# A change to a kernel

A Trainium2 kernel in raw Bass. Each change is traced through the code before it is run; then its result is given, and at the end why.

## The inputs

From the reference program:

~~~python
D_MODEL = 1024
BATCH = 1
SEQ = 512
DEPTH = 1
HEAD_DIM = 64
DIFF_WIDTH = D_MODEL // 2
NSA_WIDTH = D_MODEL - DIFF_WIDTH
DIFF_HEADS = DIFF_WIDTH // (2 * HEAD_DIM)
DIFF_V_DIM = 2 * HEAD_DIM
NSA_HEADS = NSA_WIDTH // HEAD_DIM
NSA_KV_HEADS = 2
NSA_GROUP = NSA_HEADS // NSA_KV_HEADS
CMP_BLOCK = 32
CMP_STRIDE = 16
CMP_HIDDEN = 2 * HEAD_DIM
SLC_BLOCK = 64
SLC_TOP = 16
WINDOW = 512
Q_BLOCK = 128
N_GROUPS = 8
EXPERTS_PER_GROUP = 8
N_EXPERTS = N_GROUPS * EXPERTS_PER_GROUP
TOP_K = 2
D_EXPERT = D_MODEL // 2
MOE_BLOCK = 128
NEG = -1e30
FORCE_BONUS = 1e4
EPS = 1e-6
IN_SPLITS = (DIFF_HEADS * 2 * HEAD_DIM, DIFF_HEADS * 2 * HEAD_DIM, DIFF_HEADS * DIFF_V_DIM,
             NSA_HEADS * HEAD_DIM) + (NSA_KV_HEADS * HEAD_DIM,) * 6 + (3 * NSA_HEADS,)
IN_COLS = sum(IN_SPLITS)
kernel_name = 'hymba_diffattn_nsa_hiermoe_block'
_drawn_inputs = setup_inputs
def setup_inputs(seed: int = 0) -> dict:
    key = jax.random.key(seed)
    ks = jax.random.split(key, 32)
    f32 = jnp.float32
    L, D = DEPTH, D_MODEL
    def nrm(k, shape, scale):
        return jax.random.normal(k, shape, f32) * scale
    return {
        'x': nrm(ks[0], (BATCH, SEQ, D), 1.0),
        'c': nrm(ks[1], (BATCH, D), 1.0),
        'w_ada': nrm(ks[2], (L, D, 6 * D), 0.5 * D ** -0.5),
        'b_ada': nrm(ks[3], (L, 6 * D), 0.02),
        'g_pre_mix': 1.0 + nrm(ks[4], (L, D), 0.05),
        'g_post_mix': 1.0 + nrm(ks[5], (L, D), 0.05),
        'g_pre_ffn': 1.0 + nrm(ks[6], (L, D), 0.05),
        'g_post_ffn': 1.0 + nrm(ks[7], (L, D), 0.05),
        'w_in': nrm(ks[8], (L, D, IN_COLS), D ** -0.5),
        'lam_q1': nrm(ks[9], (L, HEAD_DIM), 0.1),
        'lam_k1': nrm(ks[10], (L, HEAD_DIM), 0.1),
        'lam_q2': nrm(ks[11], (L, HEAD_DIM), 0.1),
        'lam_k2': nrm(ks[12], (L, HEAD_DIM), 0.1),
        'g_subln': 1.0 + nrm(ks[13], (L, DIFF_V_DIM), 0.05),
        'cmp_pos_k': nrm(ks[14], (L, CMP_BLOCK, HEAD_DIM), 0.1),
        'cmp_pos_v': nrm(ks[15], (L, CMP_BLOCK, HEAD_DIM), 0.1),
        'cmp_w1_k': nrm(ks[16], (L, CMP_BLOCK * HEAD_DIM, CMP_HIDDEN), (CMP_BLOCK * HEAD_DIM) ** -0.5),
        'cmp_w1_v': nrm(ks[17], (L, CMP_BLOCK * HEAD_DIM, CMP_HIDDEN), (CMP_BLOCK * HEAD_DIM) ** -0.5),
        'cmp_w2_k': nrm(ks[18], (L, CMP_HIDDEN, HEAD_DIM), CMP_HIDDEN ** -0.5),
        'cmp_w2_v': nrm(ks[19], (L, CMP_HIDDEN, HEAD_DIM), CMP_HIDDEN ** -0.5),
        'w_out': nrm(ks[20], (L, D, D), D ** -0.5),
        'w_router_grp': nrm(ks[21], (L, D, N_GROUPS), D ** -0.5),
        'b_router_grp': nrm(ks[22], (L, N_GROUPS), 0.01),
        'w_router_exp': nrm(ks[23], (L, D, N_EXPERTS), D ** -0.5),
        'b_router_exp': nrm(ks[24], (L, N_EXPERTS), 0.01),
        'w_exp_gate': nrm(ks[25], (L, N_EXPERTS, D, D_EXPERT), D ** -0.5),
        'w_exp_up': nrm(ks[26], (L, N_EXPERTS, D, D_EXPERT), D ** -0.5),
        'w_exp_down': nrm(ks[27], (L, N_EXPERTS, D_EXPERT, D), D_EXPERT ** -0.5),
    }
def setup_inputs(seed=0):
    import zlib
    import numpy as np
    out = dict(_drawn_inputs(seed))
    spreads = {}
    factors = {'g_post_ffn': 4.106,
     'lam_q1': 6.487,
     'lam_k1': 4.659,
     'cmp_pos_k': 8.0,
     'b_router_exp': 2.929}
    for name, (base, spread) in spreads.items():
        noise = np.random.default_rng([zlib.crc32(name.encode()), seed]).standard_normal(out[name].shape)
        drawn = base * np.exp(spread * noise) if base else spread * noise
        out[name] = jnp.asarray(drawn.astype(out[name].dtype))
    for name, factor in factors.items():
        out[name] = (out[name] * factor).astype(out[name].dtype)
    return out
~~~

## The kernel

This version passes the check below. Parts that the changes do not touch are left out, as marked.

~~~python
from contextlib import ExitStack
import concourse.bass as bass
from concourse import mybir
F32 = mybir.dt.float32
I32 = mybir.dt.int32
ALU = mybir.AluOpType
ACT = mybir.ActivationFunctionType
AX = mybir.AxisListType.X
P = 128
D = 1024
SEQ = 512
DC = D // P
NT = SEQ // P
HD = 64
NJ = 4
# ... lines 16 to 23 left out
EPS = 1e-6
# ... lines 25 to 27 left out
NE = 64
# ... lines 29 to 46 left out
    for name, uses in STEP_USES:
        if not (last and name in ("DQ", "DK", "ADA0", "ADA1")):
            at[name] = u
            u += uses
    return at, u
USE, USES = first_uses(False)
LAST_USE, LAST_USES = first_uses(True)
PRE_USES = 20
ALL_USES = PRE_USES + (NJ - 1) * USES + LAST_USES
PRE_PROJ = 14
NBANK = 4
# ... lines 58 to 64 stand in the diff
def build(nc, x, c, w_ada, b_ada, g_pre_mix, g_post_mix, g_pre_ffn, g_post_ffn, w_in,
          lam_q1, lam_k1, lam_q2, lam_k2, g_subln, cmp_pos_k, cmp_pos_v, cmp_w1_k, cmp_w1_v,
          cmp_w2_k, cmp_w2_v, w_out, w_router_grp, b_router_grp, w_router_exp, b_router_exp,
          w_exp_gate, w_exp_up, w_exp_down, out):
    with ExitStack() as ctx:
        def sb(name, shape, dt=F32):
            return ctx.enter_context(nc.sbuf_tensor(name, shape, dt))
        def sem(name):
            return ctx.enter_context(nc.semaphore(name))
        exp_w = sb("exp_w", [P, 2, 3 * 4096])
        stream = sb("stream", [P, 2, 4096])
        ov = sb("ov", [P, 8, SEQ])
        mods = sb("mods", [P, NJ, D])
        modsf = mods[:, :, :].rearrange("p a b -> p (a b)")
        xs = sb("xs", [P, NT, D])
# ... lines 80 to 93 left out
        small = sb("small", [P, 512])
        bias_r = sb("bias_r", [P, NR])
        w_r = sb("w_r", [P, DC, NR])
        e1 = exp_w[:, 1, :]
        hT = e1[:, 0:4096].rearrange("p (c t) -> p c t", c=DC)
# ... lines 99 to 110 left out
        bc_rows = e1[:, 0:7 * D].rearrange("p (r n) -> p r n", r=7)
        w_kv = exp_w[:, 0, 4096:4096 + DC * N_KV].rearrange("p (c n) -> p c n", c=DC)
        ada_early = [exp_w[:, 0, 0:4096], stream[:, 0, :], stream[:, 1, :],
                     mods[:, :, :].rearrange("p a b -> p (a b)")]
        kslc = sb("kslc", [P, SEQ])
        kwin = sb("kwin", [P, SEQ])
        w_slot = stream[:, 0, :].rearrange("p (c n) -> p c n", c=DC)
        ada_slot = stream[:, 1, :].rearrange("p (c n) -> p c n", c=DC)
        wo = stream[:, :, :].rearrange("p a (c n) -> p (a c) n", c=4)
        cs = small[:, 0:8]
        craw = small[:, 8:16]
        cexp = small[:, 16:24]
        shc = small[:, 24:32]
        scc = small[:, 32:40]
        gpc = small[:, 40:48]
        bsh = small[:, 48:56]
        bsc = small[:, 56:64]
        ssq = small[:, 64:68]
        rstd = small[:, 68:72]
        slope = small[:, 72:75]
        qsc = small[:, 75:78]
        sl_r = small[:, 78:81]
        qs_r = small[:, 81:84]
        mx = small[:, 84:108].rearrange("p (m t) -> p m t", m=6)
        nmx = small[:, 108:132].rearrange("p (m t) -> p m t", m=6)
        lsum = small[:, 132:156].rearrange("p (m t) -> p m t", m=6)
        rl = small[:, 156:180].rearrange("p (m t) -> p m t", m=6)
        gcur = small[:, 180:204].rearrange("p (h b t) -> p h b t", h=2, b=3)
        cmx = small[:, 204:212]
        cl = small[:, 212:220]
        lam2 = small[:, 220:222]
        lame = small[:, 222:224]
        nlam = small[:, 224:225]
        gsub = small[:, 225:226]
        gsub2 = small[:, 227:228]
        lamd = small[:, 228:229]
        ssq2 = small[:, 232:240]
        rstd2 = small[:, 240:248]
# ... lines 149 to 154 stand in the diff
        key8 = small[:, 368:376]
        addr_f = small[:, 376:384]
        addr_i = sb("addr_i", [P, 8], I32)
        val_i = sb("val_i", [P, 8], I32)
        n_over = sb("n_over", [1, 1], I32)
        over_e = sb("over_e", [1, MAX_EXTRA + 1], I32)
        sidx = sb("sidx", [P, NCOL], I32)
        scol = sb("scol", [P, 2], I32)
        ovf = ov[:, :, :].rearrange("p a b -> p (a b)")
        hbuf = qdn[:, :, :].rearrange("p a b -> p (a b)")[:, 0:1536].rearrange("p (b n) -> p b n", b=2)
        sg = [hbuf[:, b, 0:256] for b in range(2)]
        hid = [hbuf[:, b, 256:512] for b in range(2)]
        hidT = [hbuf[:, b, 512:768] for b in range(2)]
        h2 = [ov[:, :, t * P:(t + 1) * P].rearrange("p c q -> p q c") for t in range(NT)]
# ... lines 169 to 171 left out
        h2T = [e1[:, (8 + b) * D:(9 + b) * D].rearrange("p (c t) -> p c t", c=DC) for b in range(2)]
        xT = [modsf[:, b * 512:(b + 1) * 512] for b in range(2)]
# ... lines 174 to 176 left out
        xg = qdn[:, 3, :]
        tmpx = ada_acc[:, :, :].rearrange("p a b -> p (a b)")
        sqj = qdn[:, 0:2, :]
        fsqj = tmpx
        ytok = [streamf[:, t * 2 * D:(t + 1) * 2 * D] for t in range(NT)]
# ... lines 182 to 205 left out
        ps = ctx.enter_context(nc.psum_tensor("ps", [P, 8, 512], F32))
        SB, TB, OD, ON = 0, 4, 6, 7
        y_d = nc.dram_tensor("y_d", (2 * 2 * SEQ, D // 2), F32, kind="Internal").ap()
        list_d = nc.dram_tensor("list_d", (CAP * NCOL, 1), I32, kind="Internal").ap()
        d_x, d_c, d_small, d_kv, d_w1 = sem("d_x"), sem("d_c"), sem("d_small"), sem("d_kv"), sem("d_w1")
        d_nv = sem("d_nv")
        d_ada0, d_ada3, d_win, d_ada = sem("d_ada0"), sem("d_ada3"), sem("d_win"), sem("d_ada")
        d_cols, d_wo, d_bc = sem("d_cols"), sem("d_wo"), sem("d_bc")
        d_gu = [sem("d_gu0"), sem("d_gu1"), sem("d_gu2")]
        d_wd = [sem("d_wd0"), sem("d_wd1")]
        k_ident, k_zero, k_const, k_router = sem("k_ident"), sem("k_zero"), sem("k_const"), sem("k_router")
        v_step, v_loop, p_step = sem("v_step"), sem("v_loop"), sem("p_step")
        cexp_ready, acc_ready, h_ready = sem("cexp_ready"), sem("acc_ready"), sem("h_ready")
        ssq_ready, ms_ready, rt_ready, rstd_ready, xn_ready = (
            sem("ssq_ready"), sem("ms_ready"), sem("rt_ready"), sem("rstd_ready"), sem("xn_ready"))
        cols_ready, gelu_ready, lam_ready, lame_ready, gexp_ready, loop_vars = (
            sem("cols_ready"), sem("gelu_ready"), sem("lam_ready"), sem("lame_ready"), sem("gexp_ready"),
            sem("loop_vars"))
        bank_full, bank_free = sem("bank_full"), sem("bank_free")
        tbank_full, tbank_free = sem("tbank_full"), sem("tbank_free")
        adacc_ready, neg_ready, exp_done, p_ready, values_done = (
# ... lines 227 to 236 stand in the diff
        lists_empty, lists_zeroed, lists_stored, lists_loaded, addr_ready, idx_ready, over_ready = (
            sem("lists_empty"), sem("lists_zeroed"), sem("lists_stored"), sem("lists_loaded"),
            sem("addr_ready"), sem("idx_ready"), sem("over_ready"))
        sel_ready, v_moe = sem("sel_ready"), sem("v_moe")
        y_out = [sem("y_out0"), sem("y_out1")]
        idx_cp, xg_full, xg_ready, xT_full, xT_ready, gu_done, sg_ready, hid_ready, hT_full, hidT_ready, d_done, y_ready = (
            sem("idx_cp"), sem("xg_full"), sem("xg_ready"), sem("xT_full"), sem("xT_ready"), sem("gu_done"),
            sem("sg_ready"), sem("hid_ready"), sem("hT_full"), sem("hidT_ready"), sem("d_done"), sem("y_ready"))
# ... lines 245 to 252 stand in the diff
        gu_rooms = [exp_w[:, 0, 0:8192], exp_w[:, 1, 0:8192], streamf]
        gu_w = [a.rearrange("p (g c n) -> p g c n", g=2, c=DC) for a in gu_rooms]
        dn_w = [exp_w[:, b, 8192:12288].rearrange("p (h j n) -> p h j n", h=2, j=2) for b in range(2)]
        w_in_v = w_in[0].rearrange("(p c) n -> p c n", p=P)
        w_ada_v = w_ada[0].rearrange("(p c) n -> p c n", p=P)
        def xn(t):
            return ovf[:, t * D:(t + 1) * D]
        def one(ap):
            return ap.rearrange("a p n -> (a p) n")
        def load_gu(eng, e, room):
            eng.dma_start(gu_rooms[room][:, 0:4096], one(wg_v[bass.ds(e, 1)])).then_inc(d_gu[room], 16)
# ... lines 264 to 285 left out
        def _(sp):
            sp.dma_start(craw, c.rearrange("a (p n) -> (a p) n", p=P)).then_inc(d_c, 16)
            for i, s in enumerate((d_ada0, d_win, d_ada, d_ada3)):
                if i == 1:
                    sp.dma_start(xs[:, :, :], x[0].rearrange("(t p) n -> p t n", p=P)).then_inc(d_x, 16)
                sp.dma_start(ada_early[i].rearrange("p (c n) -> p c n", c=DC),
# ... lines 292 to 299 left out
            def load_ada(h, half, used):
                sp.wait_ge(adacc_ready, used + AHEAD)
                sp.dma_start(ada_slot, w_ada_v[:, :, bass.ds(h * 512 + (2 * D + half * 512), 512)]).then_inc(d_ada, 16)
# ... lines 303 to 306 left out
            with sp.Fori(0, NJ - 2) as j:
# ... lines 308 to 324 left out
            for i, v in enumerate((b_ada[0:1, 2 * D:3 * D], b_ada[0:1, 3 * D:4 * D], b_ada[0:1, 4 * D:5 * D],
                                   b_ada[0:1, 5 * D:6 * D], g_post_mix, g_pre_ffn, g_post_ffn)):
                sp.dma_start(bc_rows[:, i, :], v.to_broadcast([P, D])).then_inc(d_bc, 16)
            sp.wait_ge(mods_ready, 4)
            load_gu(sp, 1, 1)
            sp.wait_ge(mix_full, NT)
            load_gu(sp, 2, 2)
            sp.wait_ge(rout_full, NT)
# ... lines 333 to 348 left out
            with sp.Fori(0, (NE - 6) // 2) as g:
# ... lines 350 to 366 left out
            with sp.Fori(1, MAX_EXTRA) as k:
# ... lines 368 to 371 left out
            for t in range(NT):
                for kk in range(2):
                    r0 = 2 * (kk * SEQ + t * P)
                    sp.dma_start(ytok[t][:, kk * D:(kk + 1) * D],
                                 y_d[r0:r0 + 2 * P, :].rearrange("(p h) n -> p (h n)", h=2)).then_inc(y_back[t], 16)
            for t in range(NT):
                sp.wait_ge(o_ready, t + 1)
                sp.dma_start(out[0, t * P:(t + 1) * P, :], xs[:, t, :]).then_inc(stored, 16)
            sp.wait_ge(stored, 16 * NT)
        @block.gpsimd
        def _(pool):
            steps = [0]
            def step(ins):
                steps[0] += 1
                ins.then_inc(p_step, 1)
                pool.wait_ge(p_step, steps[0])
# ... lines 388 to 395 left out
                            (bias_r[:, NG:NR], b_router_exp.to_broadcast([P, NE]))]
            assert len(small_loads) == N_SMALL
            step(pool.memset(ident[:, :], 0.0))
            pool.affine_select(out=ident[:, :], in_=ident[:, :], compare_op=ALU.not_equal, fill=1.0, base=0,
                               pattern=[[-1, P]], channel_multiplier=1).then_inc(k_ident, 1)
            pool.memset(ones[:, :], 1.0).then_inc(k_ident, 1)
            pool.memset(qdn[:, :, :], 0.0).then_inc(k_zero, 1)
            pool.memset(kcp[:, :], 0.0).then_inc(k_zero, 1)
            pool.memset(vcp[:, :, :], 0.0).then_inc(k_zero, 1)
            pool.memset(ckp[:, :, 2, :], 0.0).then_inc(k_zero, 1)
            for tile_, vals in ((slope, (1.0, 1.0, 2.0 ** -4)), (sl_r, (0.25, 0.5, 0.5)),
# ... lines 407 to 412 stand in the diff
                               pattern=[[-1, SEQ]], channel_multiplier=1).then_inc(k_const, 1)
            step(pool.iota(dist_c[:, :, :], pattern=[[-P, NT], [CMP_STRIDE, NCP]], base=CMP_BLOCK - 1,
                           channel_multiplier=-1, allow_small_or_imprecise_dtypes=True))
            pool.affine_select(out=dist_c[:, :, :], in_=dist_c[:, :, :], compare_op=ALU.is_ge, fill=NEG,
                               base=-(CMP_BLOCK - 1), pattern=[[P, NT], [-CMP_STRIDE, NCP]],
                               channel_multiplier=1).then_inc(k_const, 1)
            for dst, src in small_loads:
                pool.dma_start(dst, src).then_inc(d_small, 16)
            pool.iota(val_i[:, :], pattern=[[SEQ, 2], [P, NT]], base=0, channel_multiplier=1).then_inc(p_step, 1)
            steps[0] += 1
            pool.memset(sidx[0:CAP, :], NO_ROW).then_inc(lists_empty, 1)
# ... lines 424 to 458 left out
            with pool.Fori(1, NE // 2) as g:
                for b in range(2):
                    pool.wait_ge(y_ready, g * 2 + (b + 1))
                    pool.wait_ge(y_out[b], g * 16)
                    scatter_rows(bass.ds(g * 2 + b, 1), b, idx_cp, g * 2 + (b + 1), y_out[b])
            for b in range(2):
                pool.wait_ge(y_out[b], 16 * (NE // 2))
            pool.wait_ge(over_ready, 2)
            n_blocks = pool.value_load(n_over[0:1, 0:1], min_val=0, max_val=MAX_EXTRA)
            with pool.Fori(0, MAX_EXTRA) as k:
                with pool.If(k < n_blocks):
                    pool.wait_ge(y_ready, k + (NE + 1))
# ... lines 471 to 479 stand in the diff
                return pe.matmul(out_, lhsT, rhs, start=start, stop=stop, skip_group_check=True)
            lo, hi = slice(0, HD), slice(HD, P)
            pe.wait_ge(k_ident, 2)
            def ada_columns(i):
                pe.wait_ge(acc_ready, i + 1)
                for c_ in range(DC):
                    ins = mm(ps[i % 2 * HD:(i % 2 + 1) * HD, SB + i // 2, c_:c_ + 1], ada_acc[:, i % 2, c_::DC], ones[:, 0:1])
                ins.then_inc(bank_full, 1)
            ada_columns(0)
            ada_columns(1)
            for c_ in range(DC):
                if c_ >= 2:
                    pe.wait_ge(tbank_free, c_ - 1)
                for t in range(NT):
                    pe.wait_ge(xn_ready, t + 1)
                    ins = pe.transpose(ps[:, TB + c_ % 2, t * P:(t + 1) * P], xn(t)[:, c_::DC], ident[:, :])
# ... lines 496 to 499 left out
            for i, o in enumerate((0, 128, 256, 512)):
                pe.wait_ge(bank_free, i + 1)
                for c_ in range(DC):
                    if i == 0:
                        pe.wait_ge(h_ready, c_ + 1)
                    ins = mm(ps[:, SB + i, :], w_kv[:, c_, o:o + P], hT[:, c_, :], c_ == 0, c_ == DC - 1)
# ... lines 506 to 509 left out
            for t in range(NT):
                pe.wait_ge(bank_free, 4 + t + 1)
                for o, n, at in ((384, 128, 0), (640, 152, 128)):
                    for c_ in range(DC):
                        ins = mm(ps[:, SB + t, at:at + n], hT[:, c_, t * P:(t + 1) * P], w_kv[:, c_, o:o + n],
                                 c_ == 0, c_ == DC - 1)
# ... lines 516 to 524 left out
            def project(name, u):
                if name == "DV":
                    for t in range(NT):
                        for c_ in range(DC):
                            ins = mm(ps[:, SB + u % NBANK, t * P:(t + 1) * P], hT[:, c_, t * P:(t + 1) * P],
                                     w_slot[:, c_, 256:384], c_ == 0, c_ == DC - 1)
                else:
                    o = {"DQ": 0, "DK": 128, "NQ": 384}[name]
                    for c_ in range(DC):
                        ins = mm(ps[:, SB + u % NBANK, :], w_slot[:, c_, o:o + P], hT[:, c_, :], c_ == 0, c_ == DC - 1)
# ... lines 535 to 642 left out
            with pe.Fori(0, NJ - 1) as j:
# ... lines 644 to 649 left out
            def mixer(t, halves=(0, 1)):
                for n in halves:
                    for c_ in range(DC):
                        ins = mm(ps[:, 2 * t + n, :], ov[:, c_, t * P:(t + 1) * P], wo[:, c_, n * 512:(n + 1) * 512],
                                 c_ == 0, c_ == DC - 1)
                if halves[-1] == 1:
                    ins.then_inc(mix_full, 1)
            def turn_h2(t):
                pe.wait_ge(h2_ready, t + 1)
                for c_ in range(DC):
                    ins = pe.transpose(ps[:, 2 * t + c_ // 4, (c_ % 4) * P:(c_ % 4 + 1) * P], h2_chunk(t, c_), ident[:, :])
                ins.then_inc(h2T_full, 1)
            def logits(t):
                pe.wait_ge(h2T_ready, t + 1)
                for c_ in range(DC):
                    ins = mm(ps[:, 2 * t, 0:NR], h2T[t % 2][:, c_, :], w_r[:, c_, :], c_ == 0, c_ == DC - 1)
                ins.then_inc(rout_full, 1)
# ... lines 667 to 682 left out
            def gather(b):
                for t in range(NT):
                    for h, rows in enumerate((lo, hi)):
                        ins = mm(ps[rows, 0, :].rearrange("p (c q) -> p c q", c=4), sel1[b][:, t, :],
                                 ov[:, 4 * h:4 * h + 4, t * P:(t + 1) * P], t == 0, t == NT - 1)
                ins.then_inc(xg_full, 1)
            def turn_rows():
                for i in range(4):
                    ins = pe.transpose(ps[:, 1, i * P:(i + 1) * P], xg[:, i * P:(i + 1) * P], ident[:, :])
                ins.then_inc(xT_full, 1)
            def gate_up(b, room, done):
                for c_ in range(DC):
                    for h, rows in enumerate((lo, hi)):
                        ins = mm(ps[rows, 2 + b, :].rearrange("p (g n) -> p g n", g=2), xT[b][:, c_ % 4 * P + c_ // 4 * CAP:c_ % 4 * P + (c_ // 4 + 1) * CAP],
                                 gu_w[room][:, :, c_, h * 256:(h + 1) * 256], c_ == 0, c_ == DC - 1)
                ins.then_inc(done, 1)
            def turn_hidden(b, done):
                for jj in range(2):
                    ins = pe.transpose(ps[:, 4 + b, jj * P:(jj + 1) * P], hid[b][:, jj::2], ident[:, :])
                ins.then_inc(done, 1)
            def down(b, done):
                for i in range(4):
                    hf, jj = i // 2, i % 2
                    for n, rows in enumerate((lo, hi)):
                        ins = mm(ps[rows, 6 + b, :], hidT[b][:, jj * P + hf * CAP:jj * P + (hf + 1) * CAP],
                                 dn_w[b][:, hf, jj, n * 512:(n + 1) * 512], i == 0, i == 3)
                ins.then_inc(done, 1)
            def expert(e, b, room, gu_use, use, following):
# ... lines 711 to 722 stand in the diff
            pe.wait_ge(sel_ready, 1)
            gather(0)
            pe.wait_ge(xg_ready, 1)
            turn_rows()
            for e in range(3):
                expert(e, e % 2, e, 0, e // 2, 1 - e % 2)
# ... lines 729 to 741 stand in the diff
            act.sem_inc(on_free, AHEAD)
            def cols(v):
                return v.rearrange("a (p n) -> (a p) n", p=P)
            for dst, src in ((gpc, g_pre_mix), (bsh, b_ada[0:1, 0:D]), (bsc, b_ada[0:1, D:2 * D])):
                act.dma_start(dst, cols(src)).then_inc(d_cols, 16)
            act.wait_ge(d_c, 16)
            act.activation(cexp, craw, ACT.Exp, scale=-1.0).then_inc(cexp_ready, 1)
            act.wait_ge(d_x, 16)
            for t in range(NT):
                act.activation(xn(t), xs[:, t, :], ACT.Square, accum_out=ssq[:, t:t + 1]).then_inc(ssq_ready, 1)
            act.wait_ge(ms_ready, 1)
            act.activation(rstd, ssq, ACT.Sqrt).then_inc(rt_ready, 1)
            act.wait_ge(rstd_ready, 1)
            for t in range(NT):
                act.wait_ge(ssq_ready, t + 1)
                act.activation(xn(t), xs[:, t, :], ACT.Copy, scale=rstd[:, t:t + 1]).then_inc(xn_ready, 1)
            for c_ in range(DC):
                act.wait_ge(tbank_full, c_ + 1)
                act.activation(hT[:, c_, :], ps[:, TB + c_ % 2, :], ACT.Copy).then_inc(tbank_free, 1)
            act.wait_ge(k_zero, 4)
            for w in range(2):
                act.wait_ge(tbank_full, DC + w + 1)
                act.activation(ckp[:, w, 2, 0:16], ps[:, TB + w, 0:16], ACT.Copy).then_inc(tbank_free, 1)
# ... lines 765 to 767 left out
            act.activation(gates[:, :, :], gates[:, :, :], ACT.Exp, scale=-1.0).then_inc(gexp_ready, 1)
            for w in range(2):
                act.wait_ge(bank_free, 12 + w + 1)
                act.activation(cmp_g[:, w, 0:62], cmp_h[:, w, 0:62], ACT.Gelu_apprx_tanh,
                               bias=cmp_h[:, w, 62:63]).then_inc(gelu_ready, 1)
# ... lines 773 to 776 left out
            def head_step(j, last):
                at = LAST_USE if last else USE
                def exps(m):
                    act.wait_ge(neg_ready, j * 6 + (m + 1))
                    for i in range(NT):
                        p_ = prob[:, MAPS[m][2], QOFF[i]:QOFF[i] + LEN[i]]
                        ins = act.activation(p_, p_, ACT.Exp, bias=nmx[:, m, i:i + 1], accum_out=lsum[:, m, i:i + 1])
                    ins.then_inc(exp_done, 1)
                def take(unit, k_tiles=range(NT)):
                    act.wait_ge(values_done, j * 6 + (PRE_V + unit - 1))
                    for k in k_tiles:
                        act.wait_ge(tbank_full, j * T_USES + (PRE_T + T_FIRST[unit] + k + 1))
                        act.activation(probT[:, unit % 2, TOFF[k]:TOFF[k] + TLEN[k]], ps[:, TB + k % 2, 0:TLEN[k]],
                                       ACT.Copy).then_inc(tbank_free, 1)
# ... lines 791 to 793 left out
                for hd in range(2):
                    p_ = pc[:, hd, :, :]
                    ins = act.activation(p_, p_, ACT.Exp, scale=slope[:, 1 + hd:2 + hd])
# ... lines 797 to 807 left out
                act.activation(sqv, sqv, ACT.Sqrt).then_inc(subrt_ready, 1)
# ... lines 809 to 812 left out
                for hd in range(2):
                    act.wait_ge(tbank_full, j * T_USES + (PRE_T + T_FIRST[T_C] + hd + 1))
                    act.activation(probT[0:NCP, T_C % 2, hd * SEQ:(hd + 1) * SEQ], ps[0:NCP, TB + hd, :],
                                   ACT.Copy).then_inc(tbank_free, 1)
                take(T_W1)
                act.wait_ge(values_done, j * 6 + (PRE_V + T_W1 + 1))
                act.activation(ovf[:, bass.ds(j * SEQ + 4 * SEQ, SEQ)], ps[:, ON, :], ACT.Copy).then_inc(on_free, 1)
            with act.Fori(0, NJ - 1) as j:
                head_step(j, False)
            head_step(NJ - 1, True)
            def take_h2T(t):
                act.wait_ge(h2T_full, t + 1)
                if t >= 2:
# ... lines 826 to 879 stand in the diff
                act.activation(y0, y0, ACT.Copy, scale=wts[:, t, 0:1]).then_inc(y0_ready, 1)
                if t:
                    root(t - 1)
            root(NT - 1)
        @block.vector
        def _(dve):
            dve.sem_inc(adacc_ready, AHEAD)
            dve.sem_inc(od_free, AHEAD)
            steps = [0]
            def step(ins):
                steps[0] += 1
                ins.then_inc(v_step, 1)
                dve.wait_ge(v_step, steps[0])
            def mean_square(ap, n):
                return dve.tensor_scalar(ap, ap, 1.0 / n, EPS, ALU.mult, ALU.add)
# ... lines 895 to 898 left out
            def weigh(buf, w, advance, last):
                advance(dve.tensor_scalar(ada_acc[:, buf, :], w[:, 0, :], cs[:, 0:1], None, ALU.mult))
                for c_ in range(1, DC):
                    ins = dve.scalar_tensor_tensor(ada_acc[:, buf, :], w[:, c_, :], cs[:, c_:c_ + 1],
                                                   ada_acc[:, buf, :], ALU.mult, ALU.add)
                    if c_ < DC - 1:
                        advance(ins)
                ins.then_inc(last, 1)
            for i, s in enumerate((d_ada0, d_win, d_ada, d_ada3)):
# ... lines 908 to 910 left out
                weigh(i % 2, ada_early[i].rearrange("p (c n) -> p c n", c=DC), step, acc_ready)
                if i == 0:
                    dve.wait_ge(ssq_ready, NT)
                    mean_square(ssq, D).then_inc(ms_ready, 1)
# ... lines 915 to 918 left out
            step(dve.tensor_tensor(bsc, bsc, ps[:, SB + 1, 0:DC], ALU.add))
            dve.scalar_tensor_tensor(scc, bsc, 1.0, gpc, ALU.add, ALU.mult).then_inc(cols_ready, 1)
            dve.tensor_tensor(shc, ps[:, SB, 0:DC], bsh, ALU.add).then_inc(cols_ready, 1)
            dve.wait_ge(cols_ready, 2)
            for c_ in range(DC):
# ... lines 924 to 972 left out
            dve.wait_ge(k_const, N_CONST)
# ... lines 974 to 984 left out
            def head_step(j, last):
# ... lines 986 to 1063 left out
                dve.tensor_scalar(sqv, ps[:, bank(at["SUB"]), :], 1.0 / P, EPS, ALU.mult, ALU.add).then_inc(bank_free, 1)
# ... lines 1065 to 1074 left out
                def ada_row(half):
                    full(at["ADA0"] + half)
                    dve.tensor_copy(modsf[:, bass.ds(j * D + (D + half * 512), 512)],
# ... lines 1078 to 1088 left out
                    ada_row(1)
                assert last or n[0] == V_LOOP, n[0]
            with dve.Fori(0, NJ - 1) as j:
                head_step(j, False)
            head_step(NJ - 1, True)
            dve.wait_ge(d_bc, 16 * 7)
            dve.wait_ge(bank_free, ALL_USES)
            step(dve.tensor_tensor(modsf, modsf, e1[:, 0:4 * D], ALU.add))
            dve.tensor_tensor(mods[:, 0, :], mods[:, 0, :], bc_rows[:, 4, :], ALU.mult).then_inc(mods_ready, 1)
            dve.scalar_tensor_tensor(mods[:, 2, :], mods[:, 2, :], 1.0, bc_rows[:, 5, :], ALU.add, ALU.mult).then_inc(mods_ready, 1)
            dve.tensor_tensor(mods[:, 3, :], mods[:, 3, :], bc_rows[:, 6, :], ALU.mult).then_inc(mods_ready, 2)
            dve.wait_ge(mods_ready, 4)
# ... lines 1101 to 1119 stand in the diff
            dve.wait_ge(lg_ready, NT)
            dve.wait_ge(k_router, 7)
            b8, b64 = [P, NT, NG], [P, NT, NE]
            mg, v1, v2 = rt[:, 0, :], rt[:, 2, :], rt[:, 3, :]
            e2 = rt[:, 4, :]
            def wide(ap, shape):
                return ap.unsqueeze(2).to_broadcast(shape)
            def first_max(onehot, vals, mval, keyrow, shape, kk_):
                step(dve.tensor_tensor(onehot, vals, wide(mval, shape), ALU.is_equal))
                step(dve.tensor_tensor(onehot, onehot, keyrow.unsqueeze(1).to_broadcast(shape), ALU.mult))
                step(dve.tensor_reduce(kk_, onehot, AX, ALU.max))
# ... lines 1131 to 1172 left out
            def of_chosen(out_, table):
                step(dve.tensor_tensor(pick, oh2, table, ALU.mult))
                step(dve.tensor_reduce(out_.rearrange("p (k t) -> p k t", k=2), pick, AX, ALU.add))
# ... lines 1176 to 1202 left out
            next_one_hots(0, 1, sel_ready)
# ... lines 1204 to 1206 left out
            step(dve.tensor_reduce(small[0:1, OVF:OVF + MAX_EXTRA + 1], oe, AX, ALU.add))
            dve.tensor_scalar(over_e[0:1, :], small[0:1, OVF:OVF + MAX_EXTRA + 1], float(NE - 1), None, ALU.min).then_inc(over_ready, 1)
# ... lines 1209 to 1212 left out
            def expert(e, b, following):
                dve.wait_ge(xg_full, e + 1)
                next_one_hots(following, e * 2 + 3, sel_ready)
                dve.wait_ge(sg_ready, e + 1)
                dve.tensor_tensor(hid[b], sg[b], ps[:, 2 + b, 256:512], ALU.mult).then_inc(hid_ready, 1)
                dve.wait_ge(hT_full, e + 1)
                dve.tensor_copy(hidT[b], ps[:, 4 + b, 0:256]).then_inc(hidT_ready, 1)
            with dve.Fori(0, NE // 2) as g:
                for b in range(2):
                    expert(g * 2 + b, b, 1 - b)
            dve.wait_ge(over_ready, 2)
            n_blocks = dve.value_load(n_over[0:1, 0:1], min_val=0, max_val=MAX_EXTRA)
            with dve.Fori(0, MAX_EXTRA) as k:
# ... lines 1226 to 1243 stand in the diff
        'cmp_w2_k', 'cmp_w2_v', 'w_out', 'w_router_grp', 'b_router_grp', 'w_router_exp', 'b_router_exp',
        'w_exp_gate', 'w_exp_up', 'w_exp_down']
def kernel(**inputs):
    import numpy as _np
    import concourse.bacc as _bacc
    from concourse import mybir as _mybir
    from concourse.bass_utils import run_bass_kernel_spmd as _run
    nc = _bacc.Bacc("TRN2", target_bir_lowering=False, num_devices=1)
    arrays, args = {}, []
    for name in _INS:
        a = _np.ascontiguousarray(inputs[name])
        arrays[f"in_{name}_dram"] = a
        args.append(nc.dram_tensor(f"in_{name}_dram", a.shape, _mybir.dt.from_np(a.dtype), kind="ExternalInput").ap())
    args.append(nc.dram_tensor("out_dram", (1, SEQ, D), F32, kind="ExternalOutput").ap())
# ... lines 1258 to 1260 left out
~~~

## The check

Each version is built for the chip and then run in the instruction-level simulator with its race detector on. The run must end, and the outputs must be finite and agree with the reference within bounds. A version can fail by a data race, a semaphore race, a deadlock, NaN or inf, wrong values, a read of memory that it has not written, or a refusal by the build. The simulator fills memory that was never written with NaN and refuses most reads of bytes that still belong to an earlier tile.

## Change 1, to the kernel above

~~~diff
--- before.py
+++ after.py
@@ -58,7 +58,7 @@
 PRE_T = 10
 T_USES = 22
 N_SMALL = 13
-N_CONST = 14
+N_CONST = 15
 V_LOOP = 40
 AHEAD = 1
 OVF = 400
@@ -149,6 +149,7 @@
         wts = small[:, 248:256].rearrange("p (t k) -> p t k", k=2)
         pgrp = small[:, 256:260]
         rt = small[:, 260:292].rearrange("p (a t) -> p a t", t=NT)
+        epsc = small[:, 292:293]
         extra_row = small[:, 296:360]
         ssq3 = small[:, 360:364]
         rstd3 = small[:, 364:368]
@@ -227,10 +228,10 @@
             sem("adacc_ready"), sem("neg_ready"), sem("exp_done"), sem("p_ready"), sem("values_done"))
         cmp_sub, cmp_exp, sq_ready, subrt_ready, od_free, on_free = (
             sem("cmp_sub"), sem("cmp_exp"), sem("sq_ready"), sem("subrt_ready"), sem("od_free"), sem("on_free"))
-        mods_ready, mix_full, mixsq, mixms, mixrt, x1_ready = (
-            sem("mods_ready"), sem("mix_full"), sem("mixsq"), sem("mixms"), sem("mixrt"), sem("x1_ready"))
-        x1sq, x1ms, x1rt, h2_ready, h2T_full, h2T_ready, rout_full, lg_ready = (
-            sem("x1sq"), sem("x1ms"), sem("x1rt"), sem("h2_ready"), sem("h2T_full"),
+        mods_ready, mix_full, mixsq, mixrt, x1_ready = (
+            sem("mods_ready"), sem("mix_full"), sem("mixsq"), sem("mixrt"), sem("x1_ready"))
+        x1sq, x1rt, h2_ready, h2T_full, h2T_ready, rout_full, lg_ready = (
+            sem("x1sq"), sem("x1rt"), sem("h2_ready"), sem("h2T_full"),
             sem("h2T_ready"), sem("rout_full"), sem("lg_ready"))
         eg_in, eg_out, e2_in, e2_out, m_ready, rank_full = (
             sem("eg_in"), sem("eg_out"), sem("e2_in"), sem("e2_out"), sem("m_ready"), sem("rank_full"))
@@ -245,8 +246,8 @@
         scores_seen, copy_seen = sem("scores_seen"), sem("copy_seen")
         y_back = [sem(f"y_back{t}") for t in range(NT)]
         f_scaled = sem("f_scaled")
-        y0_ready, f_ready, fsq, fms, frt, o_ready, stored = (
-            sem("y0_ready"), sem("f_ready"), sem("fsq"), sem("fms"), sem("frt"), sem("o_ready"), sem("stored"))
+        y0_ready, f_ready, fsq, frt, o_ready, stored = (
+            sem("y0_ready"), sem("f_ready"), sem("fsq"), sem("frt"), sem("o_ready"), sem("stored"))
         wg_v = w_exp_gate.rearrange("l e (p c) n -> (l e) p (c n)", p=P)
         wu_v = w_exp_up.rearrange("l e (p c) n -> (l e) p (c n)", p=P)
         wd_v = w_exp_down.rearrange("l e (h p j) n -> (l e h) p (j n)", h=2, p=P)
@@ -407,6 +408,7 @@
                                 (qsc, (SCALE, SCALE, SCALE * 16)), (qs_r, (4.0, 2.0, 2.0))):
                 for i, v in enumerate(vals):
                     pool.memset(tile_[:, i:i + 1], v).then_inc(k_const, 1)
+            pool.memset(epsc, EPS).then_inc(k_const, 1)
             step(pool.iota(dist[:, :], pattern=[[1, SEQ]], base=-(SEQ - P), channel_multiplier=-1,
                            allow_small_or_imprecise_dtypes=True))
             pool.affine_select(out=dist[:, :], in_=dist[:, :], compare_op=ALU.is_ge, fill=NEG, base=SEQ - P,
@@ -471,9 +473,9 @@
                     pool.wait_ge(y_out[0], k * 16 + 16 * (NE // 2))
                     scatter_rows(bass.ds(k + NE, 1), 0, idx_cp, k + (NE + 1), y_out[0])
                     pool.wait_ge(over_ready, 2)
-            for t in range(NT):
-                pool.wait_ge(f_scaled, t + 1)
-                pool.tensor_tensor(xs[:, t, :], xs[:, t, :], ytok[t][:, D:2 * D], ALU.add).then_inc(o_ready, 1)
+            for t in range(NT - 1):
+                pool.wait_ge(f_ready, t + 1)
+                pool.tensor_tensor(ytok[t][:, D:2 * D], ytok[t][:, 0:D], mods[:, 3, :], ALU.mult).then_inc(f_scaled, 1)
         @block.tensor
         def _(pe):
             def mm(out_, lhsT, rhs, start=True, stop=True):
@@ -711,12 +713,14 @@
                 pe.wait_ge(xT_ready, e + 1)
                 pe.wait_ge(d_gu[room], gu_use * 32 + 32)
                 gate_up(b, room, gu_done)
-                pe.wait_ge(sel_ready, e + 2)
-                gather(following)
+                if following is not None:
+                    pe.wait_ge(sel_ready, e + 2)
+                    gather(following)
                 pe.wait_ge(hid_ready, e + 1)
                 turn_hidden(b, hT_full)
-                pe.wait_ge(xg_ready, e + 2)
-                turn_rows()
+                if following is not None:
+                    pe.wait_ge(xg_ready, e + 2)
+                    turn_rows()
                 pe.wait_ge(hidT_ready, e + 1)
                 pe.wait_ge(d_wd[b], use * 32 + 32)
                 down(b, d_done)
@@ -729,13 +733,17 @@
             with pe.Fori(0, (NE - 4) // 2) as g:
                 for i in range(2):
                     expert(g * 2 + (3 + i), 1 - i, i, g + 1, g + (1 + i), i)
-            expert(NE - 1, 1, 0, NE // 2 - 1, NE // 2 - 1, 0)
+            expert(NE - 1, 1, 0, NE // 2 - 1, NE // 2 - 1, None)
             pe.wait_ge(over_ready, 2)
             n_blocks = pe.value_load(n_over[0:1, 0:1], min_val=0, max_val=MAX_EXTRA)
             with pe.Fori(0, MAX_EXTRA) as k:
                 with pe.If(k < n_blocks):
+                    pe.wait_ge(sel_ready, k + (NE + 1))
                     pe.wait_ge(y_ready, k + NE)
-                    expert(k + NE, 0, 1, k + (NE // 2 - 1), k + NE // 2, 0)
+                    gather(0)
+                    pe.wait_ge(xg_ready, k + (NE + 1))
+                    turn_rows()
+                    expert(k + NE, 0, 1, k + (NE // 2 - 1), k + NE // 2, None)
                     pe.wait_ge(over_ready, 2)
         @block.scalar
         def _(act):
@@ -826,54 +834,60 @@
                     act.wait_ge(rout_full, t - 1)
                 act.activation(h2T[t % 2], ps[:, 2 * t:2 * t + 2, :].rearrange("p a (c n) -> p (a c) n", c=4),
                                ACT.Copy).then_inc(h2T_ready, 1)
+            def root_mean(out_, sums):
+                return act.activation(out_, sums, ACT.Sqrt, scale=1.0 / D, bias=epsc)
+            act.wait_ge(k_const, N_CONST)
             act.wait_ge(mods_ready, 4)
             for t in range(NT):
                 act.wait_ge(mix_full, t + 1)
                 act.activation(sqj, ps[:, 2 * t:2 * t + 2, :], ACT.Square, accum_out=ssq2[:, t:t + 1]).then_inc(mixsq, 1)
-                act.wait_ge(mixms, t + 1)
-                act.activation(rstd2[:, t:t + 1], ssq2[:, t:t + 1], ACT.Sqrt).then_inc(mixrt, 1)
+                act.wait_ge(mixsq, t + 1)
+                root_mean(rstd2[:, t:t + 1], ssq2[:, t:t + 1]).then_inc(mixrt, 1)
                 if t:
                     take_h2T(t - 1)
                 act.wait_ge(x1_ready, t + 1)
                 act.activation(sqj, xs[:, t, :].rearrange("p (a b) -> p a b", a=2), ACT.Square,
                                accum_out=ssq2[:, 4 + t:5 + t]).then_inc(x1sq, 1)
-                act.wait_ge(x1ms, t + 1)
-                act.activation(rstd2[:, 4 + t:5 + t], ssq2[:, 4 + t:5 + t], ACT.Sqrt).then_inc(x1rt, 1)
+                act.wait_ge(x1sq, t + 1)
+                root_mean(rstd2[:, 4 + t:5 + t], ssq2[:, 4 + t:5 + t]).then_inc(x1rt, 1)
             take_h2T(NT - 1)
             act.wait_ge(eg_in, 1)
             act.activation(eg, eg, ACT.Exp).then_inc(eg_out, 1)
             act.wait_ge(e2_in, 1)
             act.activation(rt[:, 4, :], rt[:, 4, :], ACT.Exp).then_inc(e2_out, 1)
+            def take_rows(e, b):
+                act.wait_ge(xg_full, e + 1)
+                act.activation(xg, ps[:, 0, :], ACT.Copy).then_inc(xg_ready, 1)
+                act.wait_ge(xT_full, e + 1)
+                act.activation(xT[b], ps[:, 1, :], ACT.Copy).then_inc(xT_ready, 1)
             def expert(e, b, following, buffer_free):
                 act.wait_ge(gu_done, e + 1)
                 act.activation(sg[b], ps[:, 2 + b, 0:256], ACT.Silu).then_inc(sg_ready, 1)
-                act.wait_ge(xg_full, e + 2)
-                act.activation(xg, ps[:, 0, :], ACT.Copy).then_inc(xg_ready, 1)
-                act.wait_ge(xT_full, e + 2)
-                act.activation(xT[following], ps[:, 1, :], ACT.Copy).then_inc(xT_ready, 1)
+                if following is not None:
+                    take_rows(e + 1, following)
                 act.wait_ge(d_done, e + 1)
                 if buffer_free is not None:
                     act.wait_ge(y_out[b], buffer_free)
                 act.activation(yb[b], ps[:, 6 + b, :], ACT.Copy).then_inc(y_ready, 1)
-            act.wait_ge(xg_full, 1)
-            act.activation(xg, ps[:, 0, :], ACT.Copy).then_inc(xg_ready, 1)
-            act.wait_ge(xT_full, 1)
-            act.activation(xT[0], ps[:, 1, :], ACT.Copy).then_inc(xT_ready, 1)
+            take_rows(0, 0)
             for b in range(2):
                 expert(b, b, 1 - b, None)
-            with act.Fori(1, NE // 2) as g:
+            with act.Fori(1, NE // 2 - 1) as g:
                 for b in range(2):
                     expert(g * 2 + b, b, 1 - b, g * 16)
+            expert(NE - 2, 0, 1, 16 * (NE // 2 - 1))
+            expert(NE - 1, 1, None, 16 * (NE // 2 - 1))
             act.wait_ge(over_ready, 2)
             n_blocks = act.value_load(n_over[0:1, 0:1], min_val=0, max_val=MAX_EXTRA)
             with act.Fori(0, MAX_EXTRA) as k:
                 with act.If(k < n_blocks):
-                    expert(k + NE, 0, 0, k * 16 + 16 * (NE // 2))
+                    take_rows(k + NE, 0)
+                    expert(k + NE, 0, None, k * 16 + 16 * (NE // 2))
             def root(t):
                 act.wait_ge(f_ready, t + 1)
                 act.activation(fsqj, ytok[t][:, 0:D], ACT.Square, accum_out=ssq3[:, t:t + 1]).then_inc(fsq, 1)
-                act.wait_ge(fms, t + 1)
-                act.activation(rstd3[:, t:t + 1], ssq3[:, t:t + 1], ACT.Sqrt).then_inc(frt, 1)
+                act.wait_ge(fsq, t + 1)
+                root_mean(rstd3[:, t:t + 1], ssq3[:, t:t + 1]).then_inc(frt, 1)
             for t in range(NT):
                 act.wait_ge(y_back[t], 32)
                 y0 = ytok[t][:, 0:D]
@@ -1101,19 +1115,18 @@
             mixv = [ps[:, 2 * t:2 * t + 2, :] for t in range(NT)]
             for t in range(NT):
                 dve.wait_ge(mixsq, t + 1)
-                mean_square(ssq2[:, t:t + 1], D).then_inc(mixms, 1)
+                step(dve.tensor_tensor(tmpx.rearrange("p (a b) -> p a b", a=2), mixv[t],
+                                       mods[:, 0, :].rearrange("p (a b) -> p a b", a=2), ALU.mult))
                 dve.wait_ge(mixrt, t + 1)
                 step(dve.reciprocal(rstd2[:, t:t + 1], rstd2[:, t:t + 1]))
-                step(dve.scalar_tensor_tensor(tmpx.rearrange("p (a b) -> p a b", a=2), mixv[t], rstd2[:, t:t + 1],
-                                              mods[:, 0, :].rearrange("p (a b) -> p a b", a=2), ALU.mult, ALU.mult))
-                dve.tensor_tensor(xs[:, t, :], xs[:, t, :], tmpx, ALU.add).then_inc(x1_ready, 1)
-                dve.wait_ge(x1sq, t + 1)
-                mean_square(ssq2[:, 4 + t:5 + t], D).then_inc(x1ms, 1)
+                dve.scalar_tensor_tensor(xs[:, t, :], tmpx, rstd2[:, t:t + 1], xs[:, t, :], ALU.mult, ALU.add).then_inc(x1_ready, 1)
+                dve.wait_ge(x1_ready, t + 1)
+                step(dve.tensor_tensor(h2[t], xs[:, t, :].rearrange("p (q c) -> p q c", c=DC),
+                                       mods[:, 2, :].rearrange("p (q c) -> p q c", c=DC), ALU.mult))
                 dve.wait_ge(x1rt, t + 1)
                 step(dve.reciprocal(rstd2[:, 4 + t:5 + t], rstd2[:, 4 + t:5 + t]))
-                step(dve.scalar_tensor_tensor(h2[t], xs[:, t, :].rearrange("p (q c) -> p q c", c=DC), rstd2[:, 4 + t:5 + t],
-                                              mods[:, 2, :].rearrange("p (q c) -> p q c", c=DC), ALU.mult, ALU.mult))
-                dve.tensor_tensor(h2[t], h2[t], mods[:, 1, :].rearrange("p (q c) -> p q c", c=DC), ALU.add).then_inc(h2_ready, 1)
+                dve.scalar_tensor_tensor(h2[t], h2[t], rstd2[:, 4 + t:5 + t],
+                                         mods[:, 1, :].rearrange("p (q c) -> p q c", c=DC), ALU.mult, ALU.add).then_inc(h2_ready, 1)
             for t in range(NT):
                 dve.wait_ge(rout_full, t + 1)
                 dve.tensor_tensor(lg[:, t, :], ps[:, 2 * t, 0:NR], bias_r[:, :], ALU.add).then_inc(lg_ready, 1)
@@ -1226,18 +1239,19 @@
                 with dve.If(k < n_blocks):
                     expert(k + NE, 0, 0)
             def finish(t):
-                y0, y1 = ytok[t][:, 0:D], ytok[t][:, D:2 * D]
-                dve.wait_ge(fsq, t + 1)
-                mean_square(ssq3[:, t:t + 1], D).then_inc(fms, 1)
                 dve.wait_ge(frt, t + 1)
                 step(dve.reciprocal(rstd3[:, t:t + 1], rstd3[:, t:t + 1]))
-                dve.scalar_tensor_tensor(y1, y0, rstd3[:, t:t + 1], mods[:, 3, :], ALU.mult, ALU.mult).then_inc(f_scaled, 1)
+                dve.wait_ge(f_scaled, t + 1)
+                dve.scalar_tensor_tensor(xs[:, t, :], ytok[t][:, D:2 * D], rstd3[:, t:t + 1], xs[:, t, :], ALU.mult,
+                                         ALU.add).then_inc(o_ready, 1)
             for t in range(NT):
                 y0, y1 = ytok[t][:, 0:D], ytok[t][:, D:2 * D]
                 dve.wait_ge(y0_ready, t + 1)
                 dve.scalar_tensor_tensor(y0, y1, wts[:, t, 1:2], y0, ALU.mult, ALU.add).then_inc(f_ready, 1)
                 if t:
                     finish(t - 1)
+            dve.wait_ge(f_ready, NT)
+            dve.tensor_tensor(ytok[NT - 1][:, D:2 * D], ytok[NT - 1][:, 0:D], mods[:, 3, :], ALU.mult).then_inc(f_scaled, 1)
             finish(NT - 1)
 _INS = ['x', 'c', 'w_ada', 'b_ada', 'g_pre_mix', 'g_post_mix', 'g_pre_ffn', 'g_post_ffn', 'w_in',
         'lam_q1', 'lam_k1', 'lam_q2', 'lam_k2', 'g_subln', 'cmp_pos_k', 'cmp_pos_v', 'cmp_w1_k', 'cmp_w1_v',
~~~

### Trace

1. Hunks in order.
- `N_CONST` goes 14 to 15.
- New `epsc = small[:, 292:293]`.
- Semaphores `mixms`, `x1ms`, `fms` are removed.
- Pool: `memset(epsc, EPS)` increments `k_const`.
- Pool tail: for t = 0..2 it waits `f_ready`, writes `ytok[t][:, D:2*D]`, increments `f_scaled`; it no longer increments `o_ready`.
- PE `expert`: gather and `turn_rows` are skipped when `following is None`; overflow blocks gather first (banks 0, 1; `sel_ready`, `xg_ready`).
- ACT: `root_mean` (Sqrt with scale and `bias=epsc`), a `k_const` wait, own-engine waits on `mixsq`, `x1sq`, `fsq`; `take_rows`; the loop is shortened and two experts peeled.
- DVE mixer: the first products, into `tmpx` and `h2[t]`, now come before the `mixrt` and `x1rt` waits.
- DVE `finish`: waits `f_scaled`, increments `o_ready`; tile 3 is scaled on DVE and increments `f_scaled`.

2. `epsc`. `rt` covers 260:292 and `extra_row` starts at 296, so column 292 is free. One more increment matches 15, and ACT waits `k_const >= N_CONST` before the first `root_mean`. A [128,1] fp32 bias is a legal ScalarE operand, and Sqrt(ssq/D + EPS) equals the old `mean_square` followed by Sqrt. The read of `epsc` follows its write.

3. ACT chain in the mixer. Square writes `ssq2[:, t]` with `mixsq`; `act.wait_ge(mixsq, t + 1)` precedes the Sqrt. `x1sq` and `fsq` work likewise. Does the shared junk output `sqj` get overwritten unordered? Each Square is followed by a wait on its own completion count before the next Square issues. `fsqj` has the same chain through `fsq`.

4. DVE mixer, t = 0. After `mixsq >= 1` DVE reads banks 0, 1; ACT's Square on them is complete. `step` orders the `tmpx` write; `mixrt >= 1` and the stepped reciprocal precede the `xs` update, which increments `x1_ready`. `dve.wait_ge(x1_ready, 1)` lets the `h2[0]` product read `xs` while ACT reads it too: two SBUF reads. PE transposes into banks 0, 1 only after `h2_ready >= 1`, later than DVE's stepped read. At t = 1, `tmpx` is rewritten after the `x1_ready >= 1` wait, so its reader has finished. `h2[t]` overwrites `ov` columns that `mixer(t)` read; `mixsq >= t + 1` implies `mix_full >= t + 1`. The algebra (mix·g)·rstd + x and (x·s)·rstd + shift is unchanged.

5. Expert counts. PE gathers once before the loop and once in each of experts 0..62: `xg_full` reaches 64, as does `xT_full`. ACT: `take_rows(0, 0)`, then experts 0, 1, `Fori(1, 31)` gives 2..61, peeled 62 calls `take_rows(63, 1)` waiting 64; expert 63 skips. That is 64 copies. `buffer_free` for 62 and 63 is 16·31 = 496, the old g = 31 value. DVE `expert(63)` waits `xg_full >= 64`, which is met. Overflow k = 0: PE waits `sel_ready >= 65` (the old e + 2 for e = 63), gathers to 65; ACT waits 65, `xg_ready` 65, `xT_ready` 65, which PE's `expert(64)` needs. Banks 0, 1 and `xT[0]` are free, since `y_ready >= 64` follows ACT's earlier copies and `down` of expert 63. With zero overflow blocks nothing waits for 65. The lines of `next_one_hots` are left out. The counts balance.

6. Tail, Pool side. Pool waits `f_ready >= t + 1`, so DVE's read of y1 and write of y0 are complete; it writes y1 = y0·`mods[:, 3, :]`. `mods[:, 3, :]` is columns 3072:4096, clear of `xT` (0:1024). ACT reads y0 at the same time, a read against a read. All operands are SBUF, legal for GpSimd. Pool increments `f_scaled` three times, after `f_ready` 1, 2, 3.

7. Tail, DVE side by hand. t = 0: f0. t = 1: f1, `finish(0)` waits `frt >= 1`, `f_scaled >= 1`. t = 2: f2, `finish(1)` waits `f_scaled >= 2`. t = 3: f3, `finish(2)` waits `f_scaled >= 3`. Then `f_ready >= 4`, the DVE product with its increment, and `finish(3)` waiting `f_scaled >= 4`.

8. `f_scaled` now has two producers. Can different increments meet one wait? DVE's increment is issued only after `finish(2)` has passed `dve.wait_ge(f_scaled, 3)`. Until then only Pool increments, so 1, 2, 3 are Pool's. Could Pool's second product finish before its first, so that count 1 means tile 1? The Trainium skill, "TensorE: Matmul & The Clock Gate", gives GPSIMD as strict FIFO per Q7 core; each core finishes its partitions of tile 0 before those of tile 1, and completion needs all eight cores. The three products touch disjoint tiles. The value 4 needs all four increments, and the fourth is ordered after the wait for 3. That wait closes the question.

9. Deadlock in the tail? ACT scales y0(t) after `y_back[t]`, then `root(t - 1)` waits `f_ready >= t`. DVE f(t) needs `y0_ready >= t + 1`; `finish(t - 1)` needs `frt >= t`, given by `root(t - 1)`, which needs only f(t - 1). At the end `root(3)` needs f3, issued before `finish(2)`. No cycle forms. `o_ready` has one producer, DVE, four increments, matching SP's waits 1..4.

10. Removed waits. The old y1 write waited `fsq`, but Square reads only y0. The old Pool add on `xs` moved to DVE; `xs` was last written under `x1_ready`, which DVE now waits on itself, and ACT's read of `xs[t]` precedes `x1rt`, also waited. `rstd3[t]` is written by ACT, awaited through `frt`, inverted with `step`, then used as pointer scalar. `fsqj` aliases `tmpx`, last read by DVE before `x1_ready` 4, which ACT waited on. `ytok[3]` y1 is rewritten after `f_ready >= 4` covers its reader f3.

11. ACT in the last expert. Silu on bank 3 is followed by `d_done >= 64` and the copy from bank 7; different banks. DVE reads bank 3 after `sg_ready`. `hid` and `sg` reuse is gated by the unchanged `gu_done`, `hid_ready` chain.

12. Weighing. Counts balance in the main loop, the peeled experts and the overflow loop; every new read has a wait on its writer; the arithmetic is a reordering within rounding. The riskiest new access is `finish(3)` reading `ytok[3][:, D:2*D]` under the two-producer `f_scaled`; it is closed by `dve.wait_ge(f_scaled, t + 1)` at t = 3, which needs all four increments. The version should pass; a semaphore race on `f_scaled` is the most likely failure otherwise.

Verdict before the run: it passes the check (chance of passing: 80 in 100).

### Result

The version passed the check.

## Why change 1 passed

A near version failed with a data race:

~~~text
PsumBankConflict: PSUM bank conflict (core 0): DVE READ(ps) and the earlier Activation READ(ps) both use PSUM bank 0, partitions 0-31, and nothing orders them: the earlier instruction is Activation instruction #236 and engine DVE is only synchronized with Activation instructions through #235.
Prior Instruction I-2386 : ACT Activation wait:S[mix_full]>=1 out=[dt.float32@qdn_set:[[2048, 128], [1, 1024]], dt.float32@small_set+232:[[512, 128], [1, 1]]] in=[dt.float32@ps_set:[[4096, 128], [1, 1024]], 0, 1, 0] func=ActivationFunctionType.Square  update:S[mixsq]++1
[cut]
~~~

From that version to this one (the hunks that bear on the fault; 5 others are left out):

~~~diff
--- before.py
+++ after.py
@@ -1106,5 +1115,5 @@
             mixv = [ps[:, 2 * t:2 * t + 2, :] for t in range(NT)]
             for t in range(NT):
-                dve.wait_ge(mix_full, t + 1)
+                dve.wait_ge(mixsq, t + 1)
                 step(dve.tensor_tensor(tmpx.rearrange("p (a b) -> p a b", a=2), mixv[t],
                                        mods[:, 0, :].rearrange("p (a b) -> p a b", a=2), ALU.mult))
~~~

The most fragile place was the DVE product moved forward in the mixer: `tensor_tensor(tmpx..., mixv[t], mods[:, 0, :]...)` reads PSUM banks 2t and 2t+1, which ACT's Square also reads. The Trainium skill, "PSUM — Partial Sum Buffer", states the rule: two engines on one bank and quadrant at once collide, even when both only read. The message applies the same rule.

`dve.wait_ge(mixsq, t + 1)` keeps it right. The Square itself increments `mixsq` on completion, so DVE's read starts after ACT's has ended. Before the change, this wait and `dve.wait_ge(mixrt, t + 1)` both preceded the read of `mixv[t]`; now the `mixsq` wait stands alone.

The near version had `dve.wait_ge(mix_full, t + 1)` there. That orders DVE after the matmuls only, and ACT's Square is released by the same count. The message's prior instruction I-2386 is that Square for t = 0: it waits `mix_full>=1`, writes `qdn` (`sqj`) and `small_set+232` (`ssq2[:, 0]`), and updates `mixsq`. The DVE instruction is cut from the message; it is likely the product on `mixv[0]`, which covers bank 0.

The simulator pass settles nothing about the chip, where this version was not run.

The trace in hindsight. Step 4 decided it: DVE reads banks 0, 1 only after `mixsq >= 1`. Step 12 named `f_scaled` as the riskiest access; the near version's failure lies at the `mixsq` wait instead. The pass settles the doubt about a semaphore race on the two-producer `f_scaled` for the checker on this input. Whether an overflow block executed is not shown. Step 5 rested on the left-out `next_one_hots` for `sel_ready >= 65`, and said so. Step 4 rested on the left-out order of the `mixer(t)` calls, and step 10 on no left-out line using `tmpx`; neither said so.

To carry over. When a DVE read of a PSUM bank is moved earlier in raw Bass, check that it is still ordered against any ScalarE instruction reading the same bank and quadrant, as by a wait on that instruction's completion semaphore; where the ScalarE instruction is released by the same count of the matmul's semaphore, a wait on that count does not order the two.
